# A change to a kernel

A Trainium2 kernel in raw Bass. Each change is traced through the code before it is run; then its result is given, and at the end why.

## The inputs

From the reference program:

~~~python
D_MODEL = 1024
BATCH = 1
SEQ = 1024
DEPTH = 1
N_MIXERS = 3
NORM_EPS = 1e-6
POOL_WINDOWS = (2, 4, 8, 16)
POOL_GROUPS = len(POOL_WINDOWS)
POOL_CH = D_MODEL // POOL_GROUPS
SCONV_WIDTH = 3
SSM_EXPAND = 2
SSM_D_INNER = SSM_EXPAND * D_MODEL
SSM_HEAD_DIM = 64
SSM_HEADS = SSM_D_INNER // SSM_HEAD_DIM
SSM_GROUPS = 4
SSM_STATE = 128
SSM_CONV_WIDTH = 4
SSM_CHUNK = 128
SSM_CONV_DIM = SSM_D_INNER + 2 * SSM_GROUPS * SSM_STATE
SSM_IN_DIM = SSM_D_INNER + SSM_CONV_DIM + SSM_HEADS
MOE_GROUPS = 4
MOE_EXPERTS_PER_GROUP = 8
MOE_EXPERTS = MOE_GROUPS * MOE_EXPERTS_PER_GROUP
MOE_TOP_K = 2
MOE_D_FF = 512
MOE_BLOCK = 128
N_POOL_LAYERS = len(range(0, DEPTH, N_MIXERS))
N_SCONV_LAYERS = len(range(1, DEPTH, N_MIXERS))
N_SSM_LAYERS = len(range(2, DEPTH, N_MIXERS))
kernel_name = "hybrid_pool_conv_ssd_hmoe"
_drawn_inputs = setup_inputs
def setup_inputs(seed: int = 0) -> dict:
    key = jax.random.key(seed)
    ks = jax.random.split(key, 24)
    f32 = jnp.float32
    d = D_MODEL
    def nrm(k, shape, fan_in):
        return jax.random.normal(k, shape, f32) * (fan_in ** -0.5)
    def gain(k, shape):
        return 1.0 + 0.05 * jax.random.normal(k, shape, f32)
    dt0 = jnp.exp(jax.random.uniform(ks[13], (N_SSM_LAYERS, SSM_HEADS), f32)
                  * (np.log(0.1) - np.log(0.001)) + np.log(0.001))
    dt_bias = dt0 + jnp.log(-jnp.expm1(-dt0))
    a_log = jnp.log(jax.random.uniform(ks[14], (N_SSM_LAYERS, SSM_HEADS), f32, 1.0, 16.0))
    return {
        "x": jax.random.normal(ks[0], (BATCH, SEQ, d), f32),
        "norm_mix": gain(ks[1], (DEPTH, d)),
        "norm_ffn": gain(ks[2], (DEPTH, d)),
        "norm_final": gain(ks[3], (d,)),
        "pool_w": nrm(ks[4], (N_POOL_LAYERS, POOL_GROUPS, POOL_CH, POOL_CH), POOL_CH),
        "pool_scale": gain(ks[5], (N_POOL_LAYERS, d)),
        "sconv_in_w": nrm(ks[6], (N_SCONV_LAYERS, d, 3 * d), d),
        "sconv_taps": nrm(ks[7], (N_SCONV_LAYERS, SCONV_WIDTH, d), SCONV_WIDTH),
        "sconv_out_w": nrm(ks[8], (N_SCONV_LAYERS, d, d), d),
        "ssm_in_w": nrm(ks[9], (N_SSM_LAYERS, d, SSM_IN_DIM), d),
        "ssm_conv_w": nrm(ks[10], (N_SSM_LAYERS, SSM_CONV_WIDTH, SSM_CONV_DIM), SSM_CONV_WIDTH),
        "ssm_conv_b": 0.01 * jax.random.normal(ks[11], (N_SSM_LAYERS, SSM_CONV_DIM), f32),
        "ssm_dt_bias": dt_bias,
        "ssm_a_log": a_log,
        "ssm_d": gain(ks[12], (N_SSM_LAYERS, SSM_HEADS)),
        "ssm_norm_w": gain(ks[15], (N_SSM_LAYERS, SSM_D_INNER)),
        "ssm_out_w": nrm(ks[16], (N_SSM_LAYERS, SSM_D_INNER, d), SSM_D_INNER),
        "router_group_w": nrm(ks[17], (DEPTH, d, MOE_GROUPS), d),
        "router_group_b": 0.01 * jax.random.normal(ks[18], (DEPTH, MOE_GROUPS), f32),
        "router_expert_w": nrm(ks[19], (DEPTH, d, MOE_EXPERTS), d),
        "router_expert_b": 0.01 * jax.random.normal(ks[20], (DEPTH, MOE_EXPERTS), f32),
        "expert_w_gu": nrm(ks[21], (DEPTH, MOE_EXPERTS, d, 2 * MOE_D_FF), d),
        "expert_w_down": nrm(ks[22], (DEPTH, MOE_EXPERTS, MOE_D_FF, d), MOE_D_FF),
    }
def setup_inputs(seed=0):
    import zlib
    import numpy as np
    out = dict(_drawn_inputs(seed))
    spreads = {}
    factors = {'router_group_b': 3.305, 'router_expert_b': 4.576}
    for name, (base, spread) in spreads.items():
        noise = np.random.default_rng([zlib.crc32(name.encode()), seed]).standard_normal(out[name].shape)
        drawn = base * np.exp(spread * noise) if base else spread * noise
        out[name] = __import__('jax').numpy.asarray(drawn.astype(out[name].dtype))
    for name, factor in factors.items():
        out[name] = (out[name] * factor).astype(out[name].dtype)
    return out
~~~

## The kernel

This version passes the check below. Parts that the changes do not touch are left out, as marked.

~~~python
from contextlib import ExitStack
import numpy as np
import concourse.bass as bass
from concourse import mybir
def hybrid_pool_moe(nc, x, norm_mix, norm_ffn, norm_final, pool_w, pool_scale,
                    w_rg, b_rg, w_re, b_re, w_gu, w_down, out):
    f32, f32r, bf16 = mybir.dt.float32, mybir.dt.float32r, mybir.dt.bfloat16
    i32, u32 = mybir.dt.int32, mybir.dt.uint32
    ALU, ACT, AX = mybir.AluOpType, mybir.ActivationFunctionType, mybir.AxisListType.X
    P = 128
    TOKENS, D = x.shape[1], x.shape[2]
    TILES = TOKENS // P
# ... lines 13 to 15 left out
    NG = w_rg.shape[2]
    E = w_re.shape[2]
    NJ = E // NG
    NL = NG + E
    K = 2
    F = w_down.shape[2]
    KD, KF = D // P, F // P
    N = 512
    OVERFLOW = K * TOKENS // P - 1
    BLOCKS = E + OVERFLOW + 1
    FAR = 100000.0
# ... lines 27 to 39 stand in the diff
            return ctx.enter_context(nc.semaphore(name))
        KB = 1024
        ARENA = 204 * KB
        base = (nc.sbuf_base + 31) // 32 * 32
        ctx.enter_context(nc.sbuf_tensor("arena", [P, ARENA // 4], f32))
        def at(name, shape, dt, offset):
            return nc.alloc_sbuf_tensor_at(name, shape, dt, offset=base + offset)
# ... lines 47 to 57 stand in the diff
        hid = at("hid", [P, KF, P], f32, WORK + 18 * KB)
        h_hi = at("h_hi", [P, KF, P], f32r, WORK + 20 * KB)
        h_lo = at("h_lo", [P, KF, P], f32r, WORK + 22 * KB)
        ysb = at("ysb", [P, D], f32, WORK + 24 * KB)
# ... lines 62 to 76 left out
        iota_p = at("iota_p", [P, P], bf16, WORK + 20 * KB)
        iota_b = at("iota_b", [P, BLOCKS], f32, WORK + 20 * KB + 256)
        tile_no = at("tile_no", [P, K * TILES], f32, WORK + 20 * KB + 448)
        part_no = at("part_no", [P, 1], f32, WORK + 20 * KB + 512)
# ... lines 81 to 87 stand in the diff
        band_w = at("band_w", [P, NG, P], f32, RW + 20 * KB)
        halo_w = at("halo_w", [P, NG, HALO], f32, RW + 22 * KB)
        tri_f = at("tri_f", [P, P], f32, RW + 22 * KB + 256)
        nm_rows = at("nm_rows", [KD, P], f32, RW + 22 * KB + 768)
# ... lines 92 to 94 left out
        def room(first, last):
            cursor[0], cursor[1] = first, last
        def tmp(name, shape, dt=f32):
            size = int(np.prod(shape)) * (2 if dt == bf16 else 4)
            here = cursor[0]
            cursor[0] += (size + 31) // 32 * 32
            assert cursor[0] <= cursor[1], name
            return at(name, [P] + list(shape), dt, here)
        KT = K * TILES
# ... lines 104 to 114 stand in the diff
        t64 = [tmp(f"t64_{n}", [TILES, NJ]) for n in range(5)]
        t8 = [tmp(f"t8_{n}", [TILES]) for n in range(8)]
        room(WORK + 20 * KB + 576, WORK + 22 * KB)
        chosen = tmp("chosen", [TILES + 1, E], bf16)
        PAD = E // 2
        run = [tmp(f"run{n}", [PAD + E]) for n in range(2)]
# ... lines 121 to 127 stand in the diff
        k16 = [small(f"k16_{n}", [P, KT], f32) for n in range(4)]
        k16i = [small(f"k16i_{n}", [P, KT], i32) for n in range(2)]
        row16 = small("row16", [P, KT], bf16)
        slot = [small(f"slot{n}", [P, BLOCKS], f32) for n in range(2)]
        ident = small("ident", [P, P], f32)
        logit = small("logit", [P, TILES, NL], f32)
        bias = small("bias", [P, NL], f32)
        ss = small("ss", [P, TILES], f32)
        rs = small("rs", [P, TILES], f32)
        ss2 = small("ss2", [P, TILES], f32)
        rs2 = small("rs2", [P, TILES], f32)
        count0 = small("count0", [P, NG], f32)
        ncount0 = small("ncount0", [P, NG], f32)
# ... lines 141 to 150 stand in the diff
        psum = ctx.enter_context(nc.psum_tensor("psum", [P, 8, N], f32))
        bank = lambda b, n=1: psum[:, b:b + n, :].rearrange("p b n -> p (b n)")
        PT, PY, NXT, LG, MISC, SLOTS = bank(0, 2), bank(2, 2), bank(4, 2), bank(6), bank(7), bank(6)
        GU, Y, XT, HT = bank(0, 2), bank(2, 2), bank(4, 2), bank(6)
# ... lines 155 to 167 left out
        squares = sem("squares")
# ... lines 169 to 175 left out
        res_made = sem("res_made")
        squares2 = sem("squares2")
        nx_made = sem("nx_made")
# ... lines 179 to 185 left out
        e_shift = sem("e_shift")
        e_exp = sem("e_exp")
# ... lines 188 to 204 stand in the diff
        x_split = sem("x_split")
        silu_done = sem("silu_done")
# ... lines 207 to 209 left out
        h_split = sem("h_split")
        y_copied = sem("y_copied")
# ... lines 212 to 221 stand in the diff
        MAIN = E * PER_STEP
        def pair(s, j):
            if isinstance(s, int) and s == 0:
                return j
            if isinstance(s, int) and s == E:
                return PER_STEP * E - (PER_STEP - GU_PAIRS) + (j - GU_PAIRS)
            return s * PER_STEP + (j - (PER_STEP - GU_PAIRS))
        def slot_of(s0, j, ring):
# ... lines 230 to 243 stand in the diff
                with eng.Fori(0, n) as v:
                    body(v)
            return n
        @block.sync
        def _(sp):
            def load_x(i):
                sp.dma_start(res[:, i, :], x_rows[i * P:(i + 1) * P, :]).then_inc(x_in[i], 16)
            load_x(0)
            sp.dma_start(nm_rows[:], norm_mix.rearrange("a (j p) -> (a j) p", p=P)).then_inc(nm_in, 16)
            load_x(1)
            sp.dma_start(pw_in[:], pool_w[0].rearrange("g (j p) d -> p (g j) d", p=P)).then_inc(mix_w_in, 16)
            sp.dma_start(sc_all[:], pool_scale.to_broadcast([P, D])).then_inc(mix_w_in, 16)
            load_x(2)
            sp.dma_start(nf_all[:], norm_ffn.to_broadcast([P, D])).then_inc(nf_in, 16)
            sp.dma_start(wr_g[:], w_rg[0].rearrange("(p k) e -> p (k e)", k=KD)).then_inc(router_w_in, 16)
# ... lines 259 to 264 stand in the diff
                q = slot_of(s0, j, RAW)
                src = gu_rows if j < GU_PAIRS else dn_rows
# ... lines 267 to 276 stand in the diff
            main_steps(sp, step)
            sp.wait_ge(over_made, 1)
            n = sp.value_load(n_over[0:1, 0:1], min_val=0, max_val=OVERFLOW)
            with sp.If(n):
                with sp.Fori(0, n) as v:
                    e = sp.value_load(over_e[0:1, bass.ds(v, 1)], min_val=0, max_val=E - 1)
                    for j in range(PER_STEP):
                        sp.wait_ge(lo_done, v * PER_STEP + (MAIN - PER_STEP + j + 1))
                        src = gu_rows if j < GU_PAIRS else dn_rows
# ... lines 286 to 300 stand in the diff
            chain = [0]
            def link(ins):
                chain[0] += 1
                ins.then_inc(consts, 1)
                pool.wait_ge(consts, chain[0])
# ... lines 306 to 312 left out
            nc.gpsimd.affine_select(out=ident[:], in_=ident[:], compare_op=ALU.not_equal, fill=1.0,
                                    base=0, pattern=[[-1, P]], channel_multiplier=1)
            link(nc.gpsimd.affine_select(out=band_w[:], in_=band_w[:], compare_op=ALU.is_ge, fill=0.0,
                                         base=0, pattern=[[0, NG], [1, P]], channel_multiplier=-1))
            for g, w in enumerate(WINDOWS):
                last = nc.gpsimd.affine_select(out=band_w[:, g, :], in_=band_w[:, g, :],
# ... lines 319 to 321 left out
            for g, w in enumerate(WINDOWS):
                nc.gpsimd.affine_select(out=halo_w[:, g, :], in_=halo_w[:, g, :], compare_op=ALU.is_ge,
                                        fill=0.0, base=w - 1 - P, pattern=[[-1, HALO]],
                                        channel_multiplier=1)
            nc.gpsimd.affine_select(out=tri_f[:], in_=tri_f[:], compare_op=ALU.is_gt, fill=0.0,
                                    base=0, pattern=[[1, P]], channel_multiplier=-1)
            nc.gpsimd.iota(iota_p[:], [[1, P]], base=0, channel_multiplier=0,
# ... lines 329 to 335 stand in the diff
            nc.gpsimd.iota(steps7[:], [[P, OVERFLOW // 2]], base=P, channel_multiplier=0,
                           allow_small_or_imprecise_dtypes=True)
# ... lines 338 to 341 left out
            def store(i):
                pool.wait_ge(nx_made, i + 1)
# ... lines 344 to 347 left out
            for par in range(2):
                pool.wait_ge(nx_stored[par], 16 * (TILES // 2))
# ... lines 350 to 420 stand in the diff
                    act.wait_ge(pooled, i - XS + 2)
                nc.scalar.activation(xs_hi[:, i % XS, :], res[:, i, :], ACT.Identity,
                                     scale=rs[:, i:i + 1]).then_inc(xs_hi_done, 1)
            def split_pooled(i):
                act.wait_ge(pooled, i + 1)
                if i >= 1:
                    act.wait_ge(mixed, i)
                nc.scalar.activation(pt_hi[:].rearrange("p k t -> p (k t)"), PT, ACT.Copy)\
# ... lines 429 to 435 stand in the diff
                    act.wait_ge(logits_done, i - 1)
                nc.scalar.activation(nxT[:, i % 2, :, :].rearrange("p k t -> p (k t)"), NXT, ACT.Copy)\
# ... lines 438 to 443 left out
            nc.scalar.activation(pw_hi[:], pw[:], ACT.Copy).then_inc(pw_hi_done, 1)
# ... lines 445 to 457 left out
            def router_exps():
# ... lines 459 to 461 left out
                nc.scalar.activation(t8[3][:], t8[2][:], ACT.Exp).then_inc(e_exp, 1)
            def split_pair(s, s0, j, use):
                q = slot_of(s0, j, RAW)
                act.wait_ge(raw_in[q], use)
                if not (isinstance(s, int) and pair(s, j) < SPLIT):
# ... lines 467 to 476 stand in the diff
                    .then_inc(x_hi_done, 1)
            def silu_block(s, gu_end):
                act.wait_ge(pair_used, gu_end)
                if not (isinstance(s, int) and s == 0):
                    act.wait_ge(hid_made, s)
                nc.scalar.activation(silu[:], GU[:, 0:F], ACT.Silu).then_inc(silu_done, 1)
            def split_h_block(s, dn_end):
# ... lines 484 to 486 left out
                nc.scalar.activation(h_hi[:].rearrange("p k t -> p (k t)"), HT, ACT.Copy)\
                    .then_inc(h_hi_done, 1)
            def copy_y(s, dn_end):
# ... lines 490 to 502 stand in the diff
                        if s0 < E:
                            split_x_block(s)
                    if s0 == 0 and j == SPLIT:
# ... lines 506 to 512 stand in the diff
            copy_y(E - 1, MAIN)
            act.wait_ge(over_made, 1)
            n = act.value_load(n_over[0:1, 0:1], min_val=0, max_val=OVERFLOW)
            with act.If(n):
# ... lines 517 to 523 stand in the diff
                    split_x_block(v + E)
                    for j in range(GU_PAIRS):
                        over_pair(j)
                    silu_block(v + E, first + GU_PAIRS)
                    split_h_block(v + E, first)
# ... lines 529 to 545 stand in the diff
            def link(ins):
                chain[0] += 1
                ins.then_inc(dve_step, 1)
                dve.wait_ge(dve_step, chain[0])
            V = nc.vector
            def scale_x(i):
                dve.wait_ge(squares, i + 1)
                V.reciprocal(rs[:, i:i + 1], rs[:, i:i + 1]).then_inc(scales, 1)
# ... lines 554 to 559 left out
            for g, w in enumerate(WINDOWS):
                last = V.tensor_scalar(count0[:, g:g + 1], count0[:, g:g + 1], float(w), None, ALU.min)
# ... lines 562 to 579 left out
            last.then_inc(pw_made, 1)
# ... lines 581 to 591 left out
            V.tensor_tensor(pw_lo[:], pw[:], pw_hi[:].bitcast(f32), ALU.subtract).then_inc(pw_split, 1)
# ... lines 593 to 598 left out
            def add_mixed(i):
# ... lines 600 to 607 left out
                last.then_inc(res_made, 1)
            def norm_2(m):
                dve.wait_ge(squares2, m + 1)
# ... lines 611 to 614 left out
                V.scalar_tensor_tensor(nx[:, m % 2, :, :].rearrange("t k p -> t p k"),
# ... lines 616 to 618 left out
                                       ALU.mult, ALU.mult).then_inc(nx_made, 1)
# ... lines 620 to 636 left out
            def low_first(j):
                dve.wait_ge(hi_done, j + 1)
                V.tensor_tensor(w_lo[:, j, :], raw[:, j, :], w_hi[:, j, :].bitcast(f32),
                                ALU.subtract).then_inc(lo_done, 1)
            def bc(ap, axis, shape):
                return ap.unsqueeze(axis).to_broadcast(shape)
# ... lines 643 to 690 left out
            ends = a[:, PAD:]
# ... lines 692 to 697 left out
            V.tensor_copy(k16[1][:], k16i[0][:])
            link(V.tensor_tensor(prod[:], pick[:], e32[1][:].unsqueeze(1).unsqueeze(1).to_broadcast(SK),
                                 ALU.mult))
            link(V.tensor_reduce(by_k(k16[2][:]), prod[:], AX, ALU.add))
# ... lines 702 to 735 stand in the diff
                q = slot_of(s0, j, SPLIT)
                V.tensor_tensor(w_lo[:, q, :], raw[:, slot_of(s0, j, RAW), :],
                                w_hi[:, q, :].bitcast(f32), ALU.subtract).then_inc(lo_done, 1)
# ... lines 739 to 751 left out
            def low_h(s):
                dve.wait_ge(h_hi_done, s + 1)
# ... lines 754 to 760 stand in the diff
                        hidden(s - 1)
                        if s0 < E:
# ... lines 763 to 768 stand in the diff
                        low_pair(s, s0, j)
            main_steps(dve, step)
            dve.wait_ge(over_made, 1)
            n = dve.value_load(n_over[0:1, 0:1], min_val=0, max_val=OVERFLOW)
            with dve.If(n):
                with dve.Fori(0, n) as v:
                    def over_pair(j):
                        dve.wait_ge(hi_done, v * PER_STEP + (MAIN + j + 1))
                        V.tensor_tensor(w_lo[:, j % SPLIT, :], raw[:, j, :],
                                        w_hi[:, j % SPLIT, :].bitcast(f32), ALU.subtract)\
                            .then_inc(lo_done, 1)
# ... lines 780 to 782 left out
                    hidden(v + E)
# ... lines 784 to 802 stand in the diff
            pe.wait_ge(consts, 2)
            pe.wait_ge(nm_in, 16)
            nc.tensor.transpose(MISC[:, 0:KD], nm_rows[:], ident[0:KD, 0:KD]).then_inc(nm_turned, 1)
            def pool_tile(i):
# ... lines 807 to 811 left out
                for c in range(KD):
# ... lines 813 to 816 left out
                    for n, (xs, par, mask, c0, width) in enumerate(terms):
                        last = mm(PT[:, c0:c0 + width], xs[:, par, cols], mask,
                                  start=(n == 0), stop=(n == len(terms) - 1))
                last.then_inc(pooled, 1)
            def mix_tile(i):
# ... lines 822 to 824 left out
                if i >= 1:
                    pe.wait_ge(res_made, i)
# ... lines 827 to 832 left out
                last.then_inc(mixed, 1)
            def turn_tile(i):
                pe.wait_ge(nx_made, i + 1)
# ... lines 836 to 839 left out
                last.then_inc(nx_turned, 1)
            def logits_tile(i):
# ... lines 842 to 847 left out
                last.then_inc(logits_done, 1)
# ... lines 849 to 862 left out
            for i in range(TILES):
                last = mm(MISC[:, (i + 1) * E:(TILES + 1) * E].rearrange("p (i e) -> p i e", e=E), ones[:],
                          chosen[:, i:i + 1, :].to_broadcast([P, TILES - i, E]),
                          start=False, stop=(i == TILES - 1))
            last.then_inc(ranked, 1)
            pe.wait_ge(rows_made, 1)
            for n in range(KT):
                for hot in (part_of, tile_of):
                    last = mm(SLOTS[:, 0:BLOCKS], is_row[:, n, :], hot[:, n, :],
                              start=(n == 0 and hot is part_of), stop=(n == KT - 1 and hot is tile_of))
            last.then_inc(slotted, 1)
            def products(dst, hi, lo, j0, chunks, slot, cols=1024):
                for c in range(2):
                    ch = j0 + c
                    for a, b in ((hi, w_hi), (hi, w_lo), (lo, w_hi)):
                        for n in range(2):
                            last = mm(dst[:, n * N:(n + 1) * N], a[:, ch, :],
                                      b[:, slot, c * D + n * N:c * D + (n + 1) * N],
# ... lines 881 to 893 stand in the diff
                if not (isinstance(s, int) and s == 0):
                    pe.wait_ge(h_split, s)
                for c in range(KF):
                    last = nc.tensor.transpose(HT[:, c * P:(c + 1) * P], hid[:, c, :], ident[:])
                last.then_inc(hid_turned, 1)
            def gu_pair(s, j, q, slot):
# ... lines 900 to 903 left out
                pe.wait_ge(lo_done, q + 1)
                products(GU, x_hi, x_lo, 2 * j, KD, slot).then_inc(pair_used, 1)
            def dn_pair(s, j, q, slot):
                if j == 0:
                    pe.wait_ge(h_split, s + 1)
                    if not (isinstance(s, int) and s == 0):
                        pe.wait_ge(y_copied, s)
# ... lines 911 to 926 stand in the diff
                    turn_h(s)
            main_steps(pe, step)
            pe.wait_ge(over_made, 1)
# ... lines 930 to 936 stand in the diff
                    for j in range(GU_PAIRS, PER_STEP):
                        dn_pair(v + E, j - GU_PAIRS, v * PER_STEP + (MAIN + j), j % SPLIT)
_INS = ["x", "norm_mix", "norm_ffn", "norm_final", "pool_w", "pool_scale", "router_group_w",
# ... lines 940 to 953 left out
~~~

## The check

Each version is built for the chip and then run in the instruction-level simulator with its race detector on. The run must end, and the outputs must be finite and agree with the reference within bounds. A version can fail by a data race, a semaphore race, a deadlock, NaN or inf, wrong values, a read of memory that it has not written, or a refusal by the build. The simulator fills memory that was never written with NaN and refuses most reads of bytes that still belong to an earlier tile.

## Change 1, to the kernel above

~~~diff
--- before.py
+++ after.py
@@ -27,13 +27,14 @@
     PAIR = 2 * D
     PER_STEP = (KD + KF) // 2
     GU_PAIRS = KD // 2
-    RAW, SPLIT = 2 * PER_STEP, 3
+    RAW, SPLIT = 15, 3
+    UNROLL = 5
     gu_rows = w_gu[0].rearrange("e (p k) f -> e p (k f)", k=KD)
     dn_rows = w_down[0].rearrange("e (p k) d -> e p (k d)", k=KF)
     x_rows = x[0]
     out_rows = out[0]
     normed = nc.dram_tensor("normed", [TOKENS, D], f32).ap()
-    expert_out = nc.dram_tensor("expert_out", [K * TOKENS, D], f32).ap()
+    total = nc.dram_tensor("total", [TOKENS, D], f32).ap()
     ctx = ExitStack()
     with ctx:
         def sem(name):
@@ -47,11 +48,14 @@
         def small(name, shape, dt):
             return ctx.enter_context(nc.sbuf_tensor(name, shape, dt))
         raw = at("raw", [P, RAW, PAIR], f32, 0)
-        HI, LO, RES, WORK = 96 * KB, 120 * KB, 144 * KB, 176 * KB
+        EXTRA, HI, LO, WORK = 120 * KB, 128 * KB, 152 * KB, 176 * KB
+        RES_SLOT = RAW - 4
+        RES = RES_SLOT * 8 * KB
         w_hi = at("w_hi", [P, SPLIT, PAIR], f32r, HI)
         w_lo = at("w_lo", [P, SPLIT, PAIR], f32r, LO)
         res = at("res", [P, TILES, D], f32, RES)
-        xg = at("xg", [P, 2, D], f32, WORK)
+        nfin = at("nfin", [P, D], f32, EXTRA)
+        xg = at("xg", [P, D], f32, WORK)
         x_hi = at("x_hi", [P, KD, P], f32r, WORK + 8 * KB)
         x_lo = at("x_lo", [P, KD, P], f32r, WORK + 12 * KB)
         silu = at("silu", [P, F], f32, WORK + 16 * KB)
@@ -81,7 +85,7 @@
         steps7 = at("steps7", [P, OVERFLOW // 2], f32, WORK + 20 * KB + 544)
         junk = at("junk", [P, D], bf16, WORK + 22 * KB)
         nf_all = at("nf_all", [P, D], f32, WORK + 24 * KB)
-        RW = (RAW - 3) * 4 * PAIR
+        RW = RES - 3 * 4 * PAIR
         pw_in = at("pw_in", [P, KD, 2 * P], f32, RW)
         pw = at("pw", [P, KD, 2 * P], f32, RW + 8 * KB)
         sc_all = at("sc_all", [P, D], f32, RW + 16 * KB)
@@ -104,11 +108,13 @@
         room(WORK + 8 * KB, WORK + 16 * KB)
         pick = tmp("pick", [K, TILES, E])
         prod = tmp("prod", [K, TILES, E])
+        part_of = tmp("part_of", [KT, BLOCKS], bf16)
+        room(EXTRA + 4 * KB, EXTRA + 8 * KB)
         is_row = tmp("is_row", [KT, P], bf16)
         room(WORK + 24 * KB, WORK + 28 * KB)
         byg = tmp("byg", [TILES, NG, NJ])
         over = tmp("over", [E, OVERFLOW // 2])
-        part_of = tmp("part_of", [KT, BLOCKS], bf16)
+        is_blk = tmp("is_blk", [KT, BLOCKS], bf16)
         room(WORK + 22 * KB, WORK + 24 * KB)
         t32 = [tmp(f"t32_{n}", [TILES, NG]) for n in range(2)]
         first_g = tmp("first_g", [TILES, NG])
@@ -121,7 +127,8 @@
         e32 = [tmp(f"e32_{n}", [E]) for n in range(2)]
         room(WORK + 16 * KB, WORK + 18 * KB)
         tile_of = tmp("tile_of", [KT, BLOCKS], bf16)
-        room(WORK + 19 * KB + 768 + 256 - 0, WORK + 20 * KB)
+        gate_of = [at(f"gate_of{n}", [P, KT, BLOCKS], bf16, WORK + where)
+                   for n, where in enumerate((4 * KB, 4 * KB + 1536, 18 * KB))]
         late = at("late", [P, OVERFLOW + 1, E], f32, WORK + 16 * KB)
         late_n = at("late_n", [P, OVERFLOW + 1], f32, WORK + 24 * KB + 128)
         gexp = at("gexp", [P, TILES, NG], f32, WORK + 24 * KB)
@@ -141,10 +148,13 @@
         fix0 = small("fix0", [P, NG], f32)
         eps = small("eps", [P, 1], f32)
         nm = small("nm", [P, KD], f32)
-        gate = small("gate", [P, K, TILES], f32)
+        gate = small("gate", [P, KT], f32)
+        gate_rest = small("gate_rest", [P, 2, KT], f32)
+        gate_part = small("gate_part", [P, 3, KT], bf16)
+        gate_all = small("gate_all", [P, BLOCKS], f32)
+        gate_now = small("gate_now", [P, 1], f32)
         src_all = small("src_all", [P, BLOCKS], i32)
-        dst_all = small("dst_all", [P, BLOCKS], i32)
-        src_now = small("src_now", [P, 2], i32)
+        src_now = small("src_now", [P, 1], i32)
         dst_now = small("dst_now", [P, 1], i32)
         over_e = small("over_e", [P, OVERFLOW + 1], i32)
         n_over = small("n_over", [P, 1], i32)
@@ -188,17 +198,23 @@
         chosen_made = sem("chosen_made")
         ranked = sem("ranked")
         rows_made = sem("rows_made")
-        part_of_made = sem("part_of_made")
+        is_blk_made = sem("is_blk_made")
         tile_of_made = sem("tile_of_made")
         slotted = sem("slotted")
         tables_made = sem("tables_made")
+        gate_parts = sem("gate_parts")
+        gate_of_made = sem("gate_of_made")
+        gates_slotted = sem("gates_slotted")
+        gates_made = sem("gates_made")
+        res_stored = sem("res_stored")
         over_made = sem("over_made")
         raw_in = [sem(f"raw_in{i}") for i in range(RAW)]
         hi_done = sem("hi_done")
         lo_done = sem("lo_done")
         pair_used = sem("pair_used")
         idx_now = sem("idx_now")
-        gathered = [sem(f"gathered{i}") for i in range(2)]
+        gathered = sem("gathered")
+        gate_put = sem("gate_put")
         xg_clear = sem("xg_clear")
         x_turned = sem("x_turned")
         x_hi_done = sem("x_hi_done")
@@ -212,10 +228,7 @@
         y_stored = sem("y_stored")
         y_in = [sem(f"y_in{i}") for i in range(TILES)]
         nfin_in = sem("nfin_in")
-        total_made = sem("total_made")
         squares3 = sem("squares3")
-        scales3 = sem("scales3")
-        scaled3 = sem("scaled3")
         out_made = sem("out_made")
         out_stored = sem("out_stored")
         block = ctx.enter_context(nc.Block())
@@ -230,14 +243,15 @@
             return pair(s0, j) % ring
         def parts(s0):
             return [j for j in range(PER_STEP) if (j < GU_PAIRS or s0 > 0) and (j >= GU_PAIRS or s0 < E)]
-        def main_steps(eng, step, last=2):
+        def main_steps(eng, step):
+            turns = (E - 5) // UNROLL
             for s in range(3):
-                step(s, s)
-            with eng.Fori(0, (E - 2 - last) // 2) as i:
-                for u in (3, 4):
-                    step(i * 2 + u, u)
-            for s in range(E + 1 - last, E + 1):
-                step(s, s)
+                step(s, s, 0)
+            with eng.Fori(0, turns) as i:
+                for u in range(3, 3 + UNROLL):
+                    step(i * UNROLL + u, u, i)
+            for s in range(3 + turns * UNROLL, E + 1):
+                step(s, s, 0)
         def overflow_blocks(eng, body):
             n = eng.value_load(n_over[0:1, 0:1], min_val=0, max_val=OVERFLOW)
             with eng.If(n):
@@ -259,6 +273,8 @@
             sp.dma_start(wr_e[:], w_re[0].rearrange("(p k) e -> p (k e)", k=KD)).then_inc(router_w_in, 16)
             for i in range(3, TILES):
                 load_x(i)
+            sp.dma_start(nfin[:], norm_final.rearrange("(a d) -> a d", a=1).to_broadcast([P, D]))\
+                .then_inc(nfin_in, 16)
             sp.dma_start(bias[:, 0:NG], b_rg.to_broadcast([P, NG])).then_inc(bias_in, 16)
             sp.dma_start(bias[:, NG:NL], b_re.to_broadcast([P, E])).then_inc(bias_in, 16)
             def load(s, s0, j, e):
@@ -267,10 +283,17 @@
                 c = j if j < GU_PAIRS else j - GU_PAIRS
                 sp.dma_start(raw[:, q, :], src[bass.ds(e, 1), :, c * PAIR:(c + 1) * PAIR]
                              .rearrange("a p n -> (a p) n")).then_inc(raw_in[q], 16)
-            def step(s, s0):
+            def step(s, s0, turn):
                 for j in parts(s0):
-                    if isinstance(s, int) and pair(s, j) == RAW - 3:
+                    if isinstance(s, int) and pair(s, j) == RES_SLOT - 3:
                         sp.wait_ge(pw_split, 1)
+                    if isinstance(s, int) and RES_SLOT <= pair(s, j) < RAW:
+                        for i in (2 * (pair(s, j) - RES_SLOT), 2 * (pair(s, j) - RES_SLOT) + 1):
+                            sp.wait_ge(res_made, i + 1)
+                            sp.dma_start(total[i * P:(i + 1) * P, :], res[:, i, :])\
+                                .then_inc(res_stored, 16)
+                        sp.wait_ge(nx_made, i + 1)
+                        sp.wait_ge(res_stored, 16 * (i + 1))
                     if not (isinstance(s, int) and pair(s, j) < RAW):
                         sp.wait_ge(lo_done, pair(s, j) - RAW + 1)
                     load(s, s0, j, s if j < GU_PAIRS else s - 1)
@@ -286,15 +309,12 @@
                         c = j if j < GU_PAIRS else j - GU_PAIRS
                         sp.dma_start(raw[:, j, :], src[bass.ds(e, 1), :, c * PAIR:(c + 1) * PAIR]
                                      .rearrange("a p n -> (a p) n")).then_inc(raw_in[j], 16)
-            sp.wait_ge(lo_done, n * PER_STEP + MAIN)
             sp.wait_ge(y_stored, n * 16 + 16 * E)
-            by_choice = expert_out.rearrange("(k i p) d -> i p k d", k=K, p=P)
             for i in range(TILES):
-                sp.dma_start(raw[:, i, :].rearrange("p (k d) -> p k d", k=K), by_choice[i])\
-                    .then_inc(y_in[i], 16)
+                sp.dma_start(raw[:, i, 0:D], total[i * P:(i + 1) * P, :]).then_inc(y_in[i], 16)
             for i in range(TILES):
                 sp.wait_ge(out_made, i + 1)
-                sp.dma_start(out_rows[i * P:(i + 1) * P, :], raw[:, i, 0:D]).then_inc(out_stored, 16)
+                sp.dma_start(out_rows[i * P:(i + 1) * P, :], raw[:, i, D:2 * D]).then_inc(out_stored, 16)
             sp.wait_ge(out_stored, 16 * TILES)
         @block.gpsimd
         def _(pool):
@@ -329,7 +349,7 @@
                            allow_small_or_imprecise_dtypes=True)
             nc.gpsimd.iota(iota_b[:], [[1, BLOCKS]], base=0, channel_multiplier=0,
                            allow_small_or_imprecise_dtypes=True)
-            nc.gpsimd.iota(tile_no[:], [[P, KT]], base=0, channel_multiplier=0,
+            nc.gpsimd.iota(tile_no[:], [[0, K], [P, TILES]], base=0, channel_multiplier=0,
                            allow_small_or_imprecise_dtypes=True)
             nc.gpsimd.iota(part_no[:], [[0, 1]], base=1, channel_multiplier=1,
                            allow_small_or_imprecise_dtypes=True)
@@ -350,71 +370,71 @@
             pool.wait_ge(nx_turned, TILES)
             nc.gpsimd.memset(xg[:], 0.0).then_inc(xg_clear, 1)
             pool.wait_ge(xg_clear, 1)
-            pool.wait_ge(part_of_made, 1)
+            pool.wait_ge(is_blk_made, 1)
             hot = [P, KT, BLOCKS]
-            nc.gpsimd.tensor_tensor(tile_of[:], part_of[:], tile_no[:].unsqueeze(2).to_broadcast(hot),
+            nc.gpsimd.tensor_tensor(tile_of[:], is_blk[:], tile_no[:].unsqueeze(2).to_broadcast(hot),
                                     ALU.mult).then_inc(tile_of_made, 1)
             pool.wait_ge(tables_made, 1)
-            def last_row(s, rows):
-                return rows - 1 if isinstance(s, int) else pool.snap((s | (rows - 1)) & (rows - 1))
-            def gather(s, s0, copies):
-                par = s0 % 2
-                col = s if isinstance(s, int) else bass.ds(s, 1)
-                nc.gpsimd.tensor_copy(src_now[:, par:par + 1],
-                                      src_all[:, s:s + 1] if isinstance(s, int) else src_all[:, col])\
-                    .then_inc(idx_now, 1)
+            def last_row(s, more):
+                return TOKENS - 1 if isinstance(s, int) else pool.snap((s | (more * TOKENS - 1)) & (TOKENS - 1))
+            def column(s):
+                return slice(s, s + 1) if isinstance(s, int) else bass.ds(s, 1)
+            def gather(s, copies):
+                nc.gpsimd.tensor_copy(src_now[:], src_all[:, column(s)]).then_inc(idx_now, 1)
                 pool.wait_ge(idx_now, copies)
                 pool.indirect_dma_start(
-                    out=xg[:, par, :], out_offset=None, in_=normed[:, :],
-                    in_offset=bass.IndirectOffsetOnAxis(ap=src_now[:, par:par + 1].bitcast(u32), axis=0),
-                    bounds_check=last_row(s, TOKENS), oob_is_err=False).then_inc(gathered[par], 16)
+                    out=xg[:], out_offset=None, in_=normed[:, :],
+                    in_offset=bass.IndirectOffsetOnAxis(ap=src_now[:].bitcast(u32), axis=0),
+                    bounds_check=last_row(s, 1), oob_is_err=False).then_inc(gathered, 16)
             def scatter(s, copies):
-                if not (isinstance(s, int) and s == 0):
+                if isinstance(s, int) and s == 0:
+                    pool.wait_ge(res_stored, 16 * TILES)
+                    pool.wait_ge(gates_made, 1)
+                else:
                     pool.wait_ge(y_stored, s * 16)
-                nc.gpsimd.tensor_copy(dst_now[:],
-                                      dst_all[:, s:s + 1] if isinstance(s, int) else dst_all[:, bass.ds(s, 1)])\
-                    .then_inc(idx_now, 1)
+                nc.gpsimd.tensor_copy(gate_now[:], gate_all[:, column(s)]).then_inc(gate_put, 1)
+                nc.gpsimd.tensor_copy(dst_now[:], src_all[:, column(s)]).then_inc(idx_now, 1)
                 pool.wait_ge(idx_now, copies)
                 pool.wait_ge(y_copied, s + 1)
                 pool.indirect_dma_start(
-                    out=expert_out[:, :],
+                    out=total[:, :],
                     out_offset=bass.IndirectOffsetOnAxis(ap=dst_now[:].bitcast(u32), axis=0),
                     in_=ysb[:], in_offset=None,
-                    bounds_check=last_row(s, K * TOKENS), oob_is_err=False).then_inc(y_stored, 16)
-            gather(0, 0, 1)
-            gather(1, 1, 2)
-            def step(s, s0):
-                if s0 < E - 2:
+                    bounds_check=last_row(s, 2), oob_is_err=False,
+                    compute_op=ALU.add).then_inc(y_stored, 16)
+            gather(0, 1)
+            pool.wait_ge(gate_parts, 1)
+            for n in range(3):
+                last = nc.gpsimd.tensor_tensor(gate_of[n][:], is_blk[:],
+                                               gate_part[:, n, :].unsqueeze(2).to_broadcast(hot), ALU.mult)
+            last.then_inc(gate_of_made, 1)
+            def step(s, s0, turn):
+                if s0 < E - 1:
                     pool.wait_ge(x_turned, s + 1)
-                    gather(s + 2, s0 + 2, 2 * s + (2 if s0 else 3))
+                    gather(s + 1, s * 2 + (1 if s0 else 2))
                 if s0 > 0:
-                    scatter(s - 1, 2 * s + 3 if s0 < E - 2 else 2 * E - (E - s0))
-            main_steps(pool, step, 4)
+                    scatter(s - 1, s * 2 + 2 if s0 < E - 1 else E + s)
+            main_steps(pool, step)
             pool.wait_ge(over_made, 1)
             n = pool.value_load(n_over[0:1, 0:1], min_val=0, max_val=OVERFLOW)
             with pool.If(n):
                 with pool.Fori(0, n) as v:
                     pool.wait_ge(x_turned, v + E)
-                    gather(v + E, 0, v * 2 + (2 * E + 1))
+                    gather(v + E, v * 2 + (2 * E + 1))
                     scatter(v + E, v * 2 + (2 * E + 2))
-            pool.wait_ge(nfin_in, 16)
-            for m in range(TILES):
-                pool.wait_ge(scaled3, m + 1)
-                nc.gpsimd.tensor_tensor(raw[:, m, 0:D], raw[:, m, D:2 * D], nf_all[:], ALU.mult)\
-                    .then_inc(out_made, 1)
         @block.scalar
         def _(act):
             chain = [0]
-            def root_mean_square(where, i, sums, roots):
+            def root_mean_square(where, rows, i, sums, roots):
                 chain[0] += 1
-                nc.scalar.activation(where, res[:, i, :], ACT.Square, accum_out=sums[:, i:i + 1])\
+                nc.scalar.activation(where, rows, ACT.Square, accum_out=sums[:, i:i + 1])\
                     .then_inc(act_step, 1)
                 act.wait_ge(act_step, chain[0])
                 return nc.scalar.activation(roots[:, i:i + 1], sums[:, i:i + 1], ACT.Sqrt,
                                             scale=1.0 / D, bias=eps[:])
             def square(i):
                 act.wait_ge(x_in[i], 16)
-                root_mean_square(junk[:], i, ss, rs).then_inc(squares, 1)
+                root_mean_square(junk[:], res[:, i, :], i, ss, rs).then_inc(squares, 1)
             def split_x(i):
                 act.wait_ge(scales, i + 1)
                 if i >= XS:
@@ -429,7 +449,7 @@
                     .then_inc(pt_hi_done, 1)
             def square_2(i):
                 act.wait_ge(res_made, i + 1)
-                root_mean_square(junk[:], i, ss2, rs2).then_inc(squares2, 1)
+                root_mean_square(junk[:], res[:, i, :], i, ss2, rs2).then_inc(squares2, 1)
             def copy_turned(i):
                 act.wait_ge(nx_turned, i + 1)
                 if i >= 2:
@@ -467,10 +487,10 @@
                     act.wait_ge(pair_used, pair(s, j) - SPLIT + 1)
                 nc.scalar.activation(w_hi[:, slot_of(s0, j, SPLIT), :], raw[:, q, :], ACT.Copy)\
                     .then_inc(hi_done, 1)
-            def uses(s, s0, j):
+            def uses(s, s0, j, turn):
                 if isinstance(s, int):
                     return 16 * (pair(s, j) // RAW + 1)
-                return (s - s0) * 8 + 16 * (pair(s0, j) // RAW + 1)
+                return turn * (16 * UNROLL * PER_STEP // RAW) + 16 * (pair(s0, j) // RAW + 1)
             def split_x_block(s):
                 act.wait_ge(x_turned, s + 1)
                 nc.scalar.activation(x_hi[:].rearrange("p k t -> p (k t)"), XT, ACT.Copy)\
@@ -490,13 +510,14 @@
                 act.wait_ge(pair_used, dn_end)
                 if not (isinstance(s, int) and s == 0):
                     act.wait_ge(y_stored, s * 16)
-                nc.scalar.activation(ysb[:], Y, ACT.Copy).then_inc(y_copied, 1)
-            def step(s, s0):
+                act.wait_ge(gate_put, s + 1)
+                nc.scalar.activation(ysb[:], Y, ACT.Identity, scale=gate_now[:]).then_inc(y_copied, 1)
+            def step(s, s0, turn):
                 js = parts(s0)
                 for j in js:
                     if s0 == 0 and j == 0:
                         act.wait_ge(mixed, TILES)
-                    if s0 == 0 and j == SPLIT:
+                    if s0 == 0 and j == 1:
                         router_exps()
                     if s0 >= 1 and j == js[0]:
                         silu_block(s - 1, pair(s - 1, GU_PAIRS - 1) + 1 if s0 > 1 else GU_PAIRS)
@@ -506,7 +527,7 @@
                         split_x_block(s)
                     if s0 >= 1 and j == (2 if s0 < E else PER_STEP - 1):
                         split_h_block(s - 1, None if s0 == 1 else pair(s - 1, PER_STEP - 1) + 1)
-                    split_pair(s, s0, j, uses(s, s0, j))
+                    split_pair(s, s0, j, uses(s, s0, j, turn))
                     if s0 >= 2 and j == (2 if s0 < E else PER_STEP - 1):
                         copy_y(s - 2, pair(s - 1, PER_STEP - 1) + 1)
             main_steps(act, step)
@@ -517,7 +538,7 @@
                 with act.Fori(0, n) as v:
                     first = v * PER_STEP + MAIN
                     def over_pair(j):
-                        act.wait_ge(raw_in[j], v * 16 + 16 * (MAIN // RAW + 1))
+                        act.wait_ge(raw_in[j], v * 16 + 16 * ((MAIN - 1 - j) // RAW + 2))
                         act.wait_ge(pair_used, first + (j - SPLIT + 1))
                         nc.scalar.activation(w_hi[:, j % SPLIT, :], raw[:, j, :], ACT.Copy)\
                             .then_inc(hi_done, 1)
@@ -529,17 +550,9 @@
                     for j in range(GU_PAIRS, PER_STEP):
                         over_pair(j)
                     copy_y(v + E, first + PER_STEP)
-            act.wait_ge(y_stored, n * 16 + 16 * E)
-            act.dma_start(nf_all[:], norm_final.rearrange("(a d) -> a d", a=1).to_broadcast([P, D]))\
-                .then_inc(nfin_in, 16)
-            for i in range(TILES + 1):
-                if i < TILES:
-                    act.wait_ge(total_made, i + 1)
-                    root_mean_square(raw[:, i, 0:D], i, ss, rs).then_inc(squares3, 1)
-                if i >= 1:
-                    act.wait_ge(scales3, i)
-                    nc.scalar.activation(raw[:, i - 1, D:2 * D], res[:, i - 1, :], ACT.Identity,
-                                         scale=rs[:, i - 1:i]).then_inc(scaled3, 1)
+            for i in range(TILES):
+                act.wait_ge(y_in[i], 16)
+                root_mean_square(junk[:], raw[:, i, 0:D], i, ss, rs).then_inc(squares3, 1)
         @block.vector
         def _(dve):
             chain = [0]
@@ -702,34 +715,39 @@
             link(V.scalar_tensor_tensor(k16[3][:], k16[1][:], 0.0, k16[2][:], ALU.is_gt, ALU.mult))
             link(V.tensor_tensor(k16[3][:], k16[3][:], k16[1][:], ALU.add))
             link(V.tensor_tensor(k16[3][:], k16[3][:], k16[0][:], ALU.add))
-            V.tensor_tensor(part_of[:], bc(iota_b[:], 1, [P, KT, BLOCKS]), bc(k16[3][:], 2, [P, KT, BLOCKS]),
-                            ALU.is_equal).then_inc(part_of_made, 1)
+            V.tensor_tensor(is_blk[:], bc(iota_b[:], 1, [P, KT, BLOCKS]), bc(k16[3][:], 2, [P, KT, BLOCKS]),
+                            ALU.is_equal).then_inc(is_blk_made, 1)
             V.tensor_tensor(is_row[:], bc(iota_p[:], 1, [P, KT, P]), bc(row16[:], 2, [P, KT, P]),
                             ALU.is_equal)
-            dve.wait_ge(tile_of_made, 1)
-            V.tensor_scalar(part_of[:], part_of[:], part_no[:], None, ALU.mult).then_inc(rows_made, 1)
+            dve.wait_ge(is_blk_made, 1)
+            V.tensor_scalar(part_of[:], is_blk[:], part_no[:], None, ALU.mult).then_inc(rows_made, 1)
             V.tensor_copy(n_over[:], ends[:, E - 1:E])
             dve.wait_ge(slotted, 1)
             link(V.tensor_copy(slot[0][:], SLOTS[:, 0:BLOCKS]))
             link(V.tensor_scalar(slot[1][:], slot[0][:], 0.0, FAR, ALU.is_equal, ALU.mult))
-            link(V.tensor_tensor(slot[0][:], slot[1][:], slot[0][:], ALU.add))
-            V.tensor_scalar(dst_all[:], slot[0][:], -1.0, None, ALU.add)
-            link(V.tensor_scalar(slot[1][:], slot[0][:], float(TOKENS), -float(TOKENS), ALU.is_gt, ALU.mult))
             V.scalar_tensor_tensor(src_all[:], slot[1][:], -1.0, slot[0][:], ALU.add, ALU.add)\
                 .then_inc(tables_made, 1)
             V.tensor_tensor(t32[0][:], gl, bc(t8[0][:], 2, S4), ALU.subtract).then_inc(g_shift, 1)
             V.tensor_tensor(t8[2][:], t8[4][:], t8[1][:], ALU.subtract).then_inc(e_shift, 1)
-            low_first(1)
+            link(V.tensor_tensor(late[:], bc(ends, 1, [P, OVERFLOW + 1, E]),
+                                 bc(iota_b[:, 0:OVERFLOW + 1], 2, [P, OVERFLOW + 1, E]), ALU.is_le))
+            link(V.tensor_reduce(late_n[:], late[:], AX, ALU.add))
+            V.tensor_scalar(over_e[:], late_n[:], float(E - 1), None, ALU.min).then_inc(over_made, 1)
             dve.wait_ge(g_exp, 1)
             link(V.tensor_reduce(t8[5][:], gexp[:], AX, ALU.add))
             dve.wait_ge(e_exp, 1)
             link(V.scalar_tensor_tensor(t8[6][:], t8[3][:], 1.0, t8[5][:], ALU.add, ALU.mult))
-            link(V.reciprocal(gate[:, 0, :], t8[6][:]))
-            V.tensor_tensor(gate[:, 1, :], gate[:, 0, :], t8[3][:], ALU.mult)
-            link(V.tensor_tensor(late[:], bc(ends, 1, [P, OVERFLOW + 1, E]),
-                                 bc(iota_b[:, 0:OVERFLOW + 1], 2, [P, OVERFLOW + 1, E]), ALU.is_le))
-            link(V.tensor_reduce(late_n[:], late[:], AX, ALU.add))
-            V.tensor_scalar(over_e[:], late_n[:], float(E - 1), None, ALU.min).then_inc(over_made, 1)
+            link(V.reciprocal(gate[:, 0:TILES], t8[6][:]))
+            link(V.tensor_tensor(gate[:, TILES:KT], gate[:, 0:TILES], t8[3][:], ALU.mult))
+            left = gate[:]
+            for n in range(3):
+                last = V.tensor_copy(gate_part[:, n, :], left)
+                if n < 2:
+                    link(last)
+                    link(V.tensor_tensor(gate_rest[:, n, :], left, gate_part[:, n, :], ALU.subtract))
+                    left = gate_rest[:, n, :]
+            last.then_inc(gate_parts, 1)
+            low_first(1)
             low_first(2)
             def low_pair(s, s0, j):
                 dve.wait_ge(hi_done, pair(s, j) + 1)
@@ -754,7 +772,7 @@
                 V.tensor_tensor(h_lo[:].rearrange("p k t -> p (k t)"), HT,
                                 h_hi[:].rearrange("p k t -> p (k t)").bitcast(f32), ALU.subtract)\
                     .then_inc(h_split, 1)
-            def step(s, s0):
+            def step(s, s0, turn):
                 js = parts(s0)
                 for j in js:
                     if s0 >= 1 and j == js[0]:
@@ -763,6 +781,9 @@
                             low_x(s)
                     if s0 == 0 and j == SPLIT:
                         low_x(s)
+                    if s0 == 1 and j == 0:
+                        dve.wait_ge(gates_slotted, 1)
+                        V.tensor_copy(gate_all[:], MISC[:, 0:BLOCKS]).then_inc(gates_made, 1)
                     if s0 >= 1 and j == (2 if s0 < E else PER_STEP - 1):
                         low_h(s - 1)
                     if s0 > 0 or j >= SPLIT:
@@ -784,19 +805,12 @@
                     low_h(v + E)
                     for j in range(GU_PAIRS, PER_STEP):
                         over_pair(j)
-            for i in range(TILES + 1):
-                if i < TILES:
-                    dve.wait_ge(y_in[i], 16)
-                    for k in range(K):
-                        last = V.scalar_tensor_tensor(res[:, i, :], raw[:, i, k * D:(k + 1) * D],
-                                                      gate[:, k, i:i + 1], res[:, i, :],
-                                                      ALU.mult, ALU.add)
-                        if k < K - 1:
-                            link(last)
-                    last.then_inc(total_made, 1)
-                if i >= 1:
-                    dve.wait_ge(squares3, i)
-                    V.reciprocal(rs[:, i - 1:i], rs[:, i - 1:i]).then_inc(scales3, 1)
+            dve.wait_ge(nfin_in, 16)
+            for i in range(TILES):
+                dve.wait_ge(squares3, i + 1)
+                link(V.reciprocal(rs[:, i:i + 1], rs[:, i:i + 1]))
+                V.scalar_tensor_tensor(raw[:, i, D:2 * D], raw[:, i, 0:D], rs[:, i:i + 1], nfin[:],
+                                       ALU.mult, ALU.mult).then_inc(out_made, 1)
         @block.tensor
         def _(pe):
             mm = nc.tensor.matmul
@@ -881,13 +895,20 @@
                                       start=(ch == 0 and a is hi and b is w_hi),
                                       stop=(ch == chunks - 1 and a is lo))
                 return last
-            def turn_x(s, s0, landed):
-                pe.wait_ge(gathered[s0 % 2], landed)
+            def slot_gates():
+                pe.wait_ge(gate_of_made, 1)
+                for n in range(KT):
+                    for m in range(3):
+                        last = mm(MISC[:, 0:BLOCKS], is_row[:, n, :], gate_of[m][:, n, :],
+                                  start=(n == 0 and m == 0), stop=(n == KT - 1 and m == 2))
+                last.then_inc(gates_slotted, 1)
+            def turn_x(s):
+                pe.wait_ge(gathered, s * 16 + 16)
                 if not (isinstance(s, int) and s == 0):
                     pe.wait_ge(x_split, s)
                 for c in range(KD):
                     last = nc.tensor.transpose(XT[:, c * P:(c + 1) * P],
-                                               xg[:, s0 % 2, c * P:(c + 1) * P], ident[:])
+                                               xg[:, c * P:(c + 1) * P], ident[:])
                 last.then_inc(x_turned, 1)
             def turn_h(s):
                 pe.wait_ge(hid_made, s + 1)
@@ -911,16 +932,16 @@
                 pe.wait_ge(lo_done, q + 1)
                 last = products(Y, h_hi, h_lo, 2 * j, KF, slot)
                 last.then_inc(pair_used, 1)
-            turn_x(0, 0, 16)
-            def step(s, s0):
+            turn_x(0)
+            def step(s, s0, turn):
                 for j in parts(s0):
                     q = slot_of(s0, j, SPLIT)
                     if j < GU_PAIRS:
                         gu_pair(s, j, pair(s, j), q)
+                    if s0 == 0 and j == 1:
+                        slot_gates()
                     if j == GU_PAIRS - 1 and s0 < E - 1:
-                        landed = 16 * ((s + 1) // 2 + 1) if isinstance(s, int) else \
-                            (s - s0) * 8 + 16 * ((s0 + 1) // 2 + 1)
-                        turn_x(s + 1, s0 + 1, landed)
+                        turn_x(s + 1)
                     if j >= GU_PAIRS:
                         dn_pair(s - 1, j - GU_PAIRS, pair(s, j), q)
                 if s0 < E:
@@ -930,7 +951,7 @@
             n = pe.value_load(n_over[0:1, 0:1], min_val=0, max_val=OVERFLOW)
             with pe.If(n):
                 with pe.Fori(0, n) as v:
-                    turn_x(v + E, 0, v * 16 + 16 * (E // 2 + 1))
+                    turn_x(v + E)
                     for j in range(GU_PAIRS):
                         gu_pair(v + E, j, v * PER_STEP + (MAIN + j), j % SPLIT)
                     turn_h(v + E)
~~~

### Trace

1. Hunks in order.
   - Constants: RAW 12→15, UNROLL=5; DRAM `expert_out` becomes `total`.
   - Layout: EXTRA 120, HI 128, LO 152, WORK 176 KB; `res` at slot 11; `nfin` new; `xg` one buffer.
   - `RW` at slot 8.
   - Temps: `part_of` moves to WORK+12 KB, `is_row` to EXTRA+4 KB, `is_blk` new; three `gate_of` at WORK+4 KB, +5.5 KB, +18 KB.
   - Smalls: `gate`, `gate_rest`, `gate_part`, `gate_all`, `gate_now`; `dst_all` gone.
   - Semaphores: `is_blk_made`, `gate_parts`, `gate_of_made`, `gates_slotted`, `gates_made`, `res_stored`, `gate_put`; a single `gathered`.
   - `main_steps` takes UNROLL and a turn.
   - SP: `nfin` load, `res` stored to `total`, tail loads.
   - Pool: `tile_no` pattern, `tile_of` from `is_blk`, gather/scatter with accumulate, `gate_of`; the final multiply goes.
   - Act: `router_exps` at j=1, scaled `copy_y`, final squares.
   - DVE: block tables, wait changed, gate parts, `gate_all`, final scaling.
   - PE: `slot_gates`, `turn_x`.

2. Numbers: KD=8, KF=4, PER_STEP=6, GU_PAIRS=4, E=32, MAIN=192, KT=16, BLOCKS=48, OVERFLOW=15. `raw` takes 15·8 = 120 KB, so `res` (32 KB from 88 KB) covers slots 11 to 14. EXTRA holds `nfin` 4 KB and `is_row` 16·128·2 = 4096 bytes, exactly 8 KB. HI and LO are 24 KB each, and WORK 28 KB ends at 204 KB. The WORK+24 KB room holds 1024+896+1536 = 3456 of 4096 bytes. The layout fits.

3. Loop: turns = 27//5 = 5, so s runs 0..2, 3..27, 28..32. Five steps are 30 pairs, which is 0 mod 15 and mod 3, so slots repeat. `turn * (16*5*6//15)` adds 32, two loads per slot per turn. Overflow for j=0 waits 16·(191//15+2) = 224; slot 0 has 13 main loads (208), so 224 is the next one. For j=5 the value is again 16·14, with pairs 5..185 giving 13 loads. The counts agree.

4. Can `res` be overwritten too early? Pair 11 falls at s=2, j=1. SP waits `res_made`, stores tiles 0 and 1, then waits `nx_made` 2 and `res_stored` 32, which is everything issued so far. Pair 14 ends at 128. `nx_made` follows `norm_2`, which waits `squares2`. Closed by `sp.wait_ge(nx_made, i + 1)` and `sp.wait_ge(res_stored, 16 * (i + 1))`.

5. Block tables. DVE writes `is_blk` with `.then_inc(is_blk_made, 1)`. Two readers follow for the slot matmuls: Pool computes `tile_of[:]` from it and does `.then_inc(tile_of_made, 1)`; DVE computes `part_of` from it and does `.then_inc(rows_made, 1)`. PE then runs `pe.wait_ge(rows_made, 1)` and loops `for hot in (part_of, tile_of)`, using `hot[:, n, :]` as the moving operand.
   What orders Pool's write of `tile_of` before PE's read? The old code had `dve.wait_ge(tile_of_made, 1)` in front of the multiply that increments `rows_made`, so `rows_made` carried Pool's completion as well. The change replaces it with `dve.wait_ge(is_blk_made, 1)`, which covers DVE's own read of `is_blk` and says nothing of Pool.

6. Is the edge restored elsewhere? In the printed PE code `ranked` is incremented, `rows_made` is waited, and the matmuls follow at once. An earlier PE wait on `tile_of_made` could not exist in a version that passes: the ranks feed the rows that make `is_blk`, which Pool needs, so such a wait ahead of `ranked` would block. No new printed line waits on `tile_of_made`. Pool's next signals, through `gather(0, 1)`, come after `tables_made`, which comes after `slotted`, hence after the read. The engines run independently with only semaphores between them, as the Trainium skill's architecture page states.
   Schedule: DVE's `is_row` (2048 elements) and `part_of` (768) run while Pool does 768 two-input elements. Pool may even finish first, but its `memset` of `xg` and its instruction start are not bounded against that. The race is in the missing edge, whatever the timing. If PE wins, it reads stale bytes at WORK+16 KB.

7. Other places: gather and scatter counts. Gather 0 is copy 1; step 0 waits 2; step 1 waits 3 and 4; step 30 waits 61 and 62; step 31's scatter waits 63, step 32's 64; the first overflow gather waits 65 = 2E+1. `gate_now` is rewritten only after `pool.wait_ge(y_stored, s * 16)`, which implies the previous `copy_y`. These hold.

8. Is `hid` written over `gate_of[2]` (WORK+18 KB) while PE reads it? `hidden(0)` precedes the `gates_slotted` wait on DVE. `silu_block(0)` needs `pair_used` 4, and `slot_gates` is issued after pair 1. Matmuls complete in program order, by the skill's TensorE page, so the 4 implies that they ended. The wait inside `hidden` is in left-out lines, so whether it takes `silu_done` is not shown.

9. Does moving `router_exps` to j=1 block? DVE waits `g_exp` and `e_exp` before `low_first(1)`; Act needs only the shifts, which DVE issues earlier. PE pair 1 needs `lo_done` 2, after `gate_parts`, which Pool needs for `gate_of`. `slot_gates` then waits Pool, which waits nothing from PE at that point. No cycle.

10. Does `scatter(0)` block? It waits `res_stored` 128 (SP before loading pair 14, needing no `lo_done`) and `gates_made` (DVE at s=1). `copy_y(0)` in Act step 2 needs `gate_put` 1, issued before Pool waits `y_copied`. Progress holds. Accumulating DMAs are serialised by `y_stored`, and a token's two choices lie in different experts' blocks, so a destination is named once per scatter.

11. MISC is bank 7, apart from GU, Y, XT and HT; its first gate matmul has `start`, and DVE reads it after `gates_slotted`. Empty slots get gate 0 and source 99999, skipped by the bounds check. `late` overlays `tile_of` but is written after `slotted`.

12. Weighing: the pipeline counts, the slots and the gates hold where they are printed. The lost `tile_of_made` wait leaves Pool's write and PE's read of `tile_of` unordered on every schedule, and it is met early, before the expert steps. The race detector should report it; wrong rows would only be a consequence. A data race is the forecast.

Verdict before the run: it fails with a data race (chance of passing: 4 in 100).

### Result

The version failed with a data race.

~~~text
RaceCondition: Single-core race (core 0)
READ(tile_of_120) without proper synchronization with prior op WRITE(tile_of_120) which is Pool instruction #41, but this READ is only synchronized with Pool instructions through #31.
Prior Instruction I-682 :  PL TensorTensor wait:S[is_blk_made]>=1 out=[dt.bfloat16@tile_of_120_set:[[768, 128], [1, 768]]] in=[dt.bfloat16@is_blk_98_set:[[768, 128], [1, 768]], dt.float32@tile_no_78_set:[[16, 128], [1, 16], [0, 48]]] op=AluOpType.mult  update:S[tile_of_made]++1
Current Instruction I-3081 :  PE Matmult out=[dt.float32@psum_set+3072:[[4096, 128], [1, 48]]] in=[dt.bfloat16@tile_of_120_set:[[768, 128], [1, 48]], dt.bfloat16@is_row_95_set:[[2048, 128], [1, 128]]] start_tensor_calc=False stop_tensor_calc=False tile_size=(128, 128) tile_position=(0, 0) 
~~~

## Trying a fix

Step 5 found it: Pool instruction #41, I-682, writes `tile_of`, while PE's matmul I-3081 is synchronized only through Pool #31, since `rows_made` no longer carries `tile_of_made`. PE can take that wait itself, which leaves DVE's multiply free of Pool, as the change intended.

~~~diff
--- before.py
+++ after.py
@@ -881,4 +881,5 @@
             last.then_inc(ranked, 1)
             pe.wait_ge(rows_made, 1)
+            pe.wait_ge(tile_of_made, 1)
             for n in range(KT):
                 for hot in (part_of, tile_of):
~~~

PE starts the slot matmuls only after both tables exist. Pool's multiply needs only `nx_turned`, its own memset and `is_blk_made`, all supplied before this wait, so no cycle arises. `slotted` then also orders Pool's write before DVE's `late` reuses those bytes. No count or space changes. The remaining risk is a fault hidden so far, in the overlays with left-out lines, the gate matmuls or the accumulating scatter; the printed waits and counts support them. Chance of passing: 87 in 100.

The patched version passed the check.

The run confirms the missing edge and its cure at the reader; the patched version was not run on a chip. The change stays whole: DVE's multiply remains free of Pool. Of the two tables, PE's first matmul reads only `part_of`, yet it now waits for `tile_of` too. The forecast's "needs only" is false: Pool's program also passes `pool.wait_ge(nx_made, i + 1)` and the `nx_stored` waits before that multiply.

## Why change 1 failed

The deciding rule is the Trainium skill's architecture page: engines synchronise only through semaphores, and unsynced access to one memory is a real hazard. Before the change, DVE waited for Pool's multiply and only then updated `part_of` in place, so PE's single wait on DVE covered both tables. A chip could read stale bytes at WORK+16 KB in the failing version; it was not run on one.

The trace in hindsight. Step 5 decided it, by following `rows_made` back to the wait that had carried Pool's completion; step 6 rightly found no other edge.

Step 11 closes too soon: "written after `slotted`" orders `late` behind PE's reads of `tile_of`, but in the failing version not behind Pool's write of those same bytes. That is a second pair without an edge, which the message does not name. The patched version covers it, since `slotted` then follows `tile_of_made`.

Step 8 left open the unprinted wait inside `hidden`, and step 10 rests on unprinted routing for distinct experts. The patched version keeps both places unchanged and passed, so the check found no fault there.

To carry over. When a wait is dropped or retargeted, as here where an in-place update is split into two buffers, list every later reader that relied on that wait through another semaphore, and check that each still has an edge from the other engine's write. Do the same for every later writer that reuses those bytes.
